# Two-layer network with attention, state-space and pooling mixers and gated feed-forward

A Trainium2 kernel in raw Bass, and a series of changes to it. Each change is traced through the code, then its result is given.

Weight slabs stream from DRAM into `raw` on the sync queue; the Scalar engine rounds each into `whi`, the Vector engine writes the remainder into `wlo`, and the Tensor engine multiplies both with split activations into PSUM. Each compute engine runs its own program in a loop over two layers: projections, a state-space branch in four blocks, attention in four blocks, pooling, merging, layer norm and a gated feed-forward. The Pool queue loads parameters and reshuffles state-space data through `scr_u`, `scr_y` and `toep`. Counting semaphores order the engines, several seeded by Vector memsets at the start, and their thresholds are computed from the loop indices. On the Vector engine, `dve.drain()` orders many dependent instructions against each other.

## The inputs

The reference program's inputs, by name, type and shape:

~~~text
x: float32 [1, 512, 1024]
positions: int32 [1, 512]
w_in: float32 [2, 1024, 5400]
ssm_a_re: float32 [2, 32, 64]
ssm_a_im: float32 [2, 32, 64]
ssm_log_dt: float32 [2, 32]
ssm_b_re: float32 [2, 32, 64, 16]
ssm_b_im: float32 [2, 32, 64, 16]
ssm_c_re: float32 [2, 32, 16, 64]
ssm_c_im: float32 [2, 32, 16, 64]
ssm_d: float32 [2, 512]
ssm_w_glu: float32 [2, 512, 1024]
pool_w: float32 [2, 4, 128, 128]
pool_scale: float32 [2, 512]
cmp_pos: float32 [2, 2, 32, 64]
cmp_w1: float32 [2, 2, 2048, 256]
cmp_b1: float32 [2, 2, 256]
cmp_w2: float32 [2, 2, 256, 64]
w_branch: float32 [2, 3, 512, 1024]
w_out: float32 [2, 1024, 1024]
ln_g: float32 [2, 2, 1024]
ln_b: float32 [2, 2, 1024]
ffn_w_in: float32 [2, 1024, 5632]
ffn_w_out: float32 [2, 2816, 1024]
~~~

## The kernel

This version passes the check below. Parts that the changes do not touch are left out, as marked.

~~~python
import math
from contextlib import ExitStack
import numpy as np
import concourse.bass as bass
from concourse import mybir
D, S, L, P = 1024, 512, 2, 128
KD = D // P
FF = 2816
KF = FF // P
HD, CH, NCMP, CSTR = 64, 256, 31, 16
SG, SC, SN = 32, 16, 64
TAP, NCH = 8, S // 8
GP = SG // 2
ALPHA = (2 * L) ** 0.25
EPS = 1e-5
NEG = -1e30
SCALE = HD ** -0.5
GELU_A, GELU_B = 0.044715, math.sqrt(2.0 / math.pi)
MAGIC = 12582912.0
TWO_PI_1 = 6.28125
TWO_PI_2 = 0.00193500518798828125
TWO_PI_3 = 2 * math.pi - TWO_PI_1 - TWO_PI_2
PI_F = 3.1415925
# ... lines 24 to 28 left out
OGL = OB2 + 4 * NB2
OC = OGL + NGL
OO = OC + 2 * NC
OF = OO + NO
OG = OF + NF
NSLAB = OG + NG
ACT_OUTS = OGL
DGL, DC, DO, DF = 0, 8, 40, 48
DG = DF + 44
DVE_OUTS = DG + 8
SM = {}
# ... lines 40 to 45 left out
NSM = _at
CN = {}
# ... lines 48 to 51 left out
NCN = _at
def build_program(nc, wstream, w1s, smalls, norms, consts, xin, pos, out):
    f32, f32r, i32 = mybir.dt.float32, mybir.dt.float32r, mybir.dt.int32
    ACT = mybir.ActivationFunctionType
    ALU = mybir.AluOpType
    AX = mybir.AxisListType
    ds = bass.ds
    ADD, SUB, MUL, MAX, MIN = ALU.add, ALU.subtract, ALU.mult, ALU.max, ALU.min
    scr_u = nc.dram_tensor("scratch_u", (P, SC // 2 * NCH), f32).ap()
    scr_y = nc.dram_tensor("scratch_y", (P, SC // 2 * NCH), f32).ap()
    base = -(-nc.sbuf_base // 32) * 32
    used = {}
    def place(name, at, shape, dt=f32):
        n = 1
        for d in shape[1:]:
            n *= d
        used[name] = (at, at + n)
        return nc.alloc_sbuf_tensor_at(name, shape, dt, offset=base + 4 * at)
    top = [0]
    def own(name, shape, dt=f32):
        n = 1
        for d in shape[1:]:
            n *= d
        n = -(-n // 8) * 8
        t = place(name, top[0], shape, dt)
        top[0] += n
        return t
# ... lines 79 to 85 left out
    big_at = top[0]
    top[0] += 2 * KF * S
    hh = place("hh", big_at, [P, KF, S], f32r)
    hl = place("hl", big_at + KF * S, [P, KF, S], f32r)
    gates = place("gates", big_at, [P, 16, S])
    r1 = place("r1", big_at, [P, KD, S])
# ... lines 92 to 99 left out
    ys_at = top[0]
    ysh = own("ysh", [P, 4, S], f32r)
    ysl = own("ysl", [P, 4, S], f32r)
    mgh = place("mgh", ys_at, [P, KD, S], f32r)
    mgl = place("mgl", xf_at, [P, KD, S], f32r)
    cos_t = own("cos_t", [P, S])
    sin_t = own("sin_t", [P, S])
    kv_at = top[0]
    kro = own("kro", [P, 2, S])
    vtok = own("vtok", [P, 2, 4, P])
    toep = own("toep", [P, 8, P])
    sm = own("sm", [P, NSM])
    nrm = own("nrm", [P, L, 32])
    cn = own("cn", [P, NCN])
    kct = own("kct", [P, NCMP])
    vct = own("vct", [32, 2, HD])
    gq = own("gq", [P, 4, 24])
    tiny = own("tiny", [P, 64])
    pa = place("pa", big_at + 8192, [P, 10, S])
    at = big_at + 8192 + 10 * S
    def more(name, shape):
        nonlocal at
        t = place(name, at, shape)
        at += -(-int(np.prod(shape[1:])) // 8) * 8
        return t
# ... lines 125 to 188 left out
    with ctx:
        ps = ctx.enter_context(nc.psum_tensor("ps", [P, 8, S], f32))
        def sem(name):
            return ctx.enter_context(nc.semaphore(name))
# ... lines 193 to 220 left out
        r_ready, rt_psum, stats_done, var_ready, sd_ready, ln_bc, ln_psum, ln_norm, ln_x = (
            sem(n) for n in ("r_ready", "rt_psum", "stats_done", "var_ready", "sd_ready", "ln_bc", "ln_psum", "ln_norm", "ln_x"))
        ff_tanh, ff_raw, ff_hi, ff_ready = sem("ff_tanh"), sem("ff_raw"), sem("ff_hi"), sem("ff_ready")
        r_kept, out_done = sem("r_kept"), sem("out_done")
        block = ctx.enter_context(nc.Block())
        def smv(name, *shape):
            a, b = SM[name]
            v = sm[:, a:b]
            if len(shape) == 2:
                v = v.rearrange("p (a b) -> p a b", a=shape[0])
            return v
        def cnv(name):
            a, b = CN[name]
            return cn[:, a:b]
        def bc(ap, axis, n):
            v = ap.unsqueeze(axis)
            shape = list(v.shape)
            shape[axis] = n
            return v.to_broadcast(shape)
        @block.sync
        def _(sp):
            with sp.Fori(0, L * NSLAB // 2) as h:
                for s in range(2):
                    sp.wait_ge(lo_ready, h * 2 + (s + 1))
                    sp.dma_start(raw[:, s, :], wstream[ds(h * 2 + s, 1), :, :].rearrange("a p n -> p (a n)"))\
                        .then_inc(raw_loaded[s], 16)
            sp.wait_ge(lo_ready, L * NSLAB + 1)
            sp.dma_start(raw[:, 0, :], wstream[L * NSLAB - 1, :, :]).then_inc(raw_loaded[0], 16)
            sp.wait_ge(x_ready, 4 + 8 * L)
            sp.dma_start(out, xf[:, :, :]).then_inc(out_done, 16)
            sp.wait_ge(out_done, 16)
        @block.gpsimd
        def _(pool):
            def wait(signal, value):
                pool.wait_ge(signal, value)
                pool.wait_ge(toep_zero, 1)
            pool.dma_start(xf[:, :, :], xin).then_inc(x_in, 16)
            pool.dma_start(cn[:, :], consts).then_inc(consts_in, 16)
            pool.dma_start(nrm[:, :, :], norms).then_inc(consts_in, 16)
            pool.dma_start(kro[:, 0, :].bitcast(i32), pos.partition_broadcast(P)).then_inc(consts_in, 16)
            pool.memset(toep[:, :, :], 0.0).then_inc(toep_zero, 1)
            pool.wait_ge(toep_zero, 1)
            with pool.Fori(0, L) as l:
                wait(mix_ready, l * 4)
                pool.dma_start(sm[:, :], smalls[ds(l, 1), :, :].rearrange("a p n -> p (a n)")).then_inc(small_in, 16)
                wait(dve_out_freed, l * DVE_OUTS + 4)
                for j in range(2):
                    pool.dma_start(w1[:, j, :], w1s[ds(l * 2 + j, 1), :, :].rearrange("a p n -> p (a n)")).then_inc(w1_in[j], 16)
                for j in range(2):
                    wait(z_perm, l * 2 + (j + 1))
                    for e in range(2):
                        for h in range(2):
                            pool.dma_start(z2[64 * e:64 * e + 64, j, h, :], zpm[64 * h:64 * h + 64, j, e, :]).then_inc(z2_in[j], 16)
                with pool.Fori(0, 4) as j:
                    b = l * 4 + j
                    wait(ubl_ready, b + 1)
                    for t in range(TAP):
                        pool.dma_start(scr_u[SC * t:SC * t + SC, :].rearrange("c (g n) -> g c n", n=NCH), ubl[:, t, :]).then_inc(u_stored, 16)
                    wait(u_stored, (b + 1) * 128)
                    pool.dma_start(u8[:, :, :].rearrange("p g n -> p (g n)"), scr_u).then_inc(u8_in, 16)
                    wait(ka_ready, b + 1)
                    for t in range(TAP):
                        pool.dma_start(toep[SC * t:SC * t + SC, :, SC * t:P], kam[:, :, 0:P - SC * t]).then_inc(toep_in, 16)
                    wait(y8_ready, b + 1)
                    pool.dma_start(scr_y, y8[:, :, :].rearrange("p g n -> p (g n)")).then_inc(y_stored, 16)
                    wait(y_stored, b * 16 + 16)
                    for t in range(TAP):
                        pool.dma_start(yfm[:, t, :], scr_y[SC * t:SC * t + SC, :].rearrange("c (g n) -> g c n", n=NCH)).then_inc(yfm_in, 16)
        @block.tensor
        def _(pe):
            def products(bank, slot, blocks, hi, lo, first=True, last=True):
                for i, (blk, k) in enumerate(blocks):
                    wh = whi[:, slot, blk * P:blk * P + P]
                    wl = wlo[:, slot, blk * P:blk * P + P]
                    pe.matmul(ps[:, bank, :], wh, hi[:, k, :], start=first and i == 0, stop=False)
                    pe.matmul(ps[:, bank, :], wh, lo[:, k, :], start=False, stop=False)
                    m = pe.matmul(ps[:, bank, :], wl, hi[:, k, :], start=False, stop=last and i == len(blocks) - 1)
                return m
            all_k = [(k, k) for k in range(KD)]
            def x_slab(h, c, bank, freed, o):
                pe.wait_ge(lo_ready, h * 2 + (c + 3))
                pe.wait_ge(freed, o)
                products(bank, c % 2, all_k, xh, xl).then_inc(slab_done, 1)
            ident = cnv("ident")
            pe.wait_ge(consts_in, 48)
            with pe.Fori(0, L) as l:
                hl_ = l * (NSLAB // 2)
                ao = l * ACT_OUTS
                do = l * DVE_OUTS
                pe.wait_ge(x_ready, l * 8 + 4)
                pe.wait_ge(small_in, l * 16 + 16)
                pe.wait_ge(dve_out_freed, do + 4)
                wg = smv("wg", KD, 24)
                for t in range(4):
# ... lines 315 to 321 left out
                for i in range(3):
                    pe.wait_ge(act_out_freed, ao + 2 + (i + 1))
                    pe.matmul(ps[:, 4 + i, :], cnv("rot"), pa[:, i, :], start=True, stop=True).then_inc(krot_psum, 1)
                pe.wait_ge(act_out_freed, ao + 2 + 6)
                for v in range(2):
                    for t in range(4):
                        m = pe.transpose(ps[:, 2 + v, P * t:P * t + P], pa[:, 4 + v, P * t:P * t + P], ident)
                    m.then_inc(vtok_psum, 1)
                with pe.Fori(0, NA2 // 2) as i:
                    for c in range(2):
                        x_slab(hl_ + (OA2 // 2) + i, c, c, act_out_freed, ao + OA2 + i * 2 + (c + 1))
                for j in range(2):
                    pe.wait_ge(z_ready, l * 2 + (j + 1))
# ... lines 335 to 354 left out
                with pe.Fori(0, 4) as j:
                    b = l * 4 + j
                    h = hl_ + OB1 // 2 + j
                    for c in range(2):
                        x_slab(h, c, c, act_out_freed, ao + OB1 + j * 2 + (c + 1))
                    pe.wait_ge(mats_ready, b + 1)
                    pe.wait_ge(kc_ready, l + 1)
                    pe.wait_ge(y8_ready, b)
                    for q in range(2):
                        for g in range(4):
                            m = pe.transpose(ps[:, 4 + q, P * g:P * g + P], vmat[:, q, g, :], ident)
                    m.then_inc(vt_psum, 1)
                    for par in range(2):
                        rows = slice(64 * par, 64 * par + 64)
# ... lines 369 to 385 left out
                        for gp in range(4):
                            o = ps[:, 6 + par, gp * NCH:(gp + 1) * NCH]
                            pe.matmul(o, toep[:, 2 * gp + par, :], u8[:, 2 * gp + par, :], start=True, stop=False)
                            pe.matmul(o, wmat[rows, 0, gp, SC:9 * SC], hst[rows, 0, gp, 0:NCH], start=False, stop=False)
                            m = pe.matmul(o, wmat[rows, 1, gp, SC:9 * SC], hst[rows, 1, gp, 0:NCH], start=False, stop=True)
                    m.then_inc(y_psum, 1)
                with pe.Fori(0, 4) as j:
                    b = l * 4 + j
                    h = hl_ + OB2 // 2 + j * 2
                    def slab(c):
                        x_slab(h, c, c % 2, act_out_freed, ao + OB2 + j * 4 + (c + 1))
                    slab(0)
                    slab(1)
                    pe.wait_ge(act_out_freed, ao + OB2 + j * 4 + 3)
                    pe.wait_ge(y8_ready, l * 4 + 4)
                    pe.matmul(ps[:, 6, :], cnv("rot"), qraw[:, :], start=True, stop=True).then_inc(q_rot_psum, 1)
                    slab(2)
                    pe.wait_ge(q_ready, b + 1)
                    for kv in range(2):
                        rows = slice(64 * kv, 64 * kv + 64)
                        for t in range(4):
                            m = pe.matmul(ps[:, 4 + kv, NCMP * t:NCMP * t + NCMP], qro[rows, P * t:P * t + P], kct[rows, :],
                                          start=True, stop=True)
                    m.then_inc(cs_psum, 1)
                    slab(3)
                    def scores(s):
                        kv, t = s // 4, s % 4
                        rows = slice(64 * kv, 64 * kv + 64)
                        n = P * (t + 1)
                        for br in range(2):
                            m = pe.matmul(ps[:, 4 + br, 0:n], qro[rows, P * t:P * t + P], kro[rows, br, 0:n], start=True, stop=True)
                        m.then_inc(s_psum, 1)
                    pe.wait_ge(cs_shift, b + 1)
                    scores(0)
                    pe.wait_ge(cs_ready, b + 1)
                    for i in range(8):
                        m = pe.transpose(ps[0:NCMP, 2 + i // 4, P * (i % 4):P * (i % 4) + P], pc[:, i, :], ident)
                    m.then_inc(cs_tpsum, 1)
                    pe.wait_ge(vtok_ready, l + 1)
                    for s in range(8):
                        kv, t = s // 4, s % 4
                        pe.wait_ge(s_ready, b * 8 + (s + 1))
                        if s == 0:
                            pe.wait_ge(cs_tready, b + 1)
                        for br in range(2):
# ... lines 431 to 447 left out
                pe.wait_ge(o_ready, l * 4 + 5)
                for g in range(4):
                    src = (pla if g % 2 == 0 else plb)[:, g, :]
                    pe.matmul(ps[:, 4 + g, :], wp[:, g, :], src, start=True, stop=True).then_inc(mix_psum, 1)
                four = [(k, k) for k in range(4)]
                four_up = [(4 + k, k) for k in range(4)]
                with pe.Fori(0, NGL // 2) as i:
                    h = hl_ + OGL // 2 + i
                    pe.wait_ge(ys_ready, l * 4 + 4)
                    pe.wait_ge(act_out_freed, ao + ACT_OUTS + 2)
                    for c in range(2):
                        pe.wait_ge(lo_ready, h * 2 + (c + 3))
                        pe.wait_ge(dve_out_freed, do + DGL + i * 4 + (2 * c + 2))
                        products(2 * c, c, four, ysh, ysl)
                        products(2 * c + 1, c, four_up, ysh, ysl).then_inc(slab_done, 1)
                with pe.Fori(0, 2) as i:
                    pe.wait_ge(glu_ready, l * 4 + 4)
                    pe.wait_ge(mix_ready, l * 4 + 4)
                    for c in range(10):
                        q = c % 5
                        h = hl_ + OC // 2 + i * 5
                        first = do + DC + i * 16 + (8 * (c // 5))
                        bank = (0, 2, 0, 1, 2)[q]
                        if q in (2, 3):
                            x_slab(h, c, bank, dve_out_freed, first + (4 + (q - 2) + 1))
                            continue
                        pe.wait_ge(lo_ready, h * 2 + (c + 3))
                        pe.wait_ge(dve_out_freed, first + {0: 2, 1: 4, 4: 8}[q])
                        hi, lo = {0: (glh, gll), 1: (plh, pll), 4: (nsh, nsl)}[q]
                        products(bank, c % 2, four, hi, lo)
                        products(bank + 1, c % 2, four_up, hi, lo).then_inc(slab_done, 1)
                def to_tokens(rbuf, m, count):
                    pe.wait_ge(r_ready, count + 1)
                    pe.wait_ge(stats_done, count + 1)
                    for t in range(4):
                        x = pe.transpose(ps[:, 4 + m % 2, P * t:P * t + P], rbuf[:, m, P * t:P * t + P], ident)
                    x.then_inc(rt_psum, 1)
                def spread(n):
                    pe.wait_ge(ln_bc, n + 1)
                    for w in range(2):
                        for t in range(4):
                            x = pe.transpose(ps[:, 6 + w, P * t:P * t + P], lnbc[:, w, t, :], ident)
                    x.then_inc(ln_psum, 1)
                pe.wait_ge(mg_ready, l * 4 + 4)
                for c in range(NO):
                    pe.wait_ge(lo_ready, (hl_ + OO // 2) * 2 + (c + 3))
                    pe.wait_ge(dve_out_freed, do + DO + (c + 1))
                    products(c % 4, c % 2, all_k, mgh, mgl).then_inc(slab_done, 1)
                    if c:
# ... lines 497 to 499 left out
                with pe.Fori(0, NF // 4) as i:
                    for c in range(4):
                        h = hl_ + OF // 2 + i * 2
                        pe.wait_ge(lo_ready, h * 2 + (c + 3))
                        pe.wait_ge(dve_out_freed, do + DF + i * 4 + (c + 1))
                        for k in range(KD):
                            if c == 0 and k % 2 == 0:
                                pe.wait_ge(x_ready, l * 8 + (4 + k // 2 + 1))
                            m = products(c, c % 2, [(k, k)], xh, xl, k == 0, k == KD - 1)
                        m.then_inc(slab_done, 1)
                with pe.Fori(0, 4) as i:
                    pe.wait_ge(ff_ready, l * KF + KF)
                    for o in range(2):
                        for q in range(3):
                            c = 3 * o + q
                            pe.wait_ge(lo_ready, (hl_ + OG // 2 + i * 3) * 2 + (c + 3))
                            if q == 0:
                                pe.wait_ge(dve_out_freed, do + DG + i * 2 + (o + 3))
                            blocks = [(k, 8 * q + k) for k in range(min(8, KF - 8 * q))]
                            products(o, c % 2, blocks, hh, hl, q == 0, q == 2).then_inc(slab_done, 1)
                            if q == 0 and o == 1:
# ... lines 521 to 524 left out
        def _(act):
            def split_hi(h, c):
                act.wait_ge(raw_loaded[c % 2], (h + (c // 2 + 1)) * 16)
                act.wait_ge(slab_done, h * 2 + (c + 1))
                act.activation(whi[:, c % 2, :], raw[:, c % 2, :], ACT.Copy).then_inc(hi_ready, 1)
            def slab_out(h, c):
                act.wait_ge(slab_done, h * 2 + (c + 3))
            def ln_part(rbuf, l, w, n):
                act.wait_ge(var_ready, n + 1)
                act.activation(lnrs[:, :], lnrs[:, :], ACT.Sqrt).then_inc(sd_ready, 1)
                for g in range(4):
                    act.wait_ge(ln_norm, n * 4 + (g + 1))
                    for m in (2 * g, 2 * g + 1):
                        gain = nrm[:, ds(l, 1), 16 * w + m]
                        shift = nrm[:, ds(l, 1), 16 * w + 8 + m]
                        act.activation(xh[:, m, :], rbuf[:, m, :], ACT.Identity, bias=shift, scale=gain)
                        x = act.activation(rbuf[:, m, :], rbuf[:, m, :], ACT.Identity, bias=shift, scale=gain)
                    x.then_inc(ln_x, 1)
# ... lines 543 to 549 left out
            with act.Fori(0, L) as l:
# ... lines 551 to 553 left out
                def project(n, off, dst):
                    with act.Fori(0, n // 2) as i:
                        h = hl_ + off // 2 + i
                        for c in range(2):
                            split_hi(h, c + 1)
                            slab_out(h, c)
                            act.activation(pa[:, ds(i * 2 + (dst + c), 1), :].rearrange("p a n -> p (a n)"), ps[:, c, :], ACT.Copy)\
                               .then_inc(act_out_freed, 1)
                project(NA1, OA1, 0)
                act.wait_ge(vtok_psum, l * 2 + 2)
                act.activation(vtok[:, :, :, :].rearrange("p v t d -> p (v t d)"), ps[:, 2:4, :].rearrange("p b n -> p (b n)"), ACT.Copy)\
                   .then_inc(vtok_ready, 1)
                project(NA2, OA2, 6)
                act.wait_ge(hid_psum, l + 1)
# ... lines 568 to 580 left out
                with act.Fori(0, 4) as j:
                    b = l * 4 + j
                    h = hl_ + OB1 // 2 + j
                    split_hi(h, 1)
                    slab_out(h, 0)
                    act.activation(upool[:, ds(j, 1), :].rearrange("p a n -> p (a n)"), ps[:, 0, :], ACT.Copy).then_inc(act_out_freed, 1)
                    split_hi(h, 2)
                    slab_out(h, 1)
                    act.activation(gates[:, ds(j, 1), :].rearrange("p a n -> p (a n)"), ps[:, 1, :], ACT.Tanh, scale=0.5).then_inc(act_out_freed, 1)
                    act.wait_ge(vt_psum, b + 1)
                    act.activation(vt[:, :, :, :].rearrange("p q g n -> p (q g n)"), ps[:, 4:6, :].rearrange("p b n -> p (b n)"), ACT.Copy)\
                       .then_inc(vt_ready, 1)
                    act.wait_ge(ka_psum, b + 1)
                    for par in range(2):
                        x = act.activation(kam[:, :, :].rearrange("p (g q) n -> p q g n", q=2)[:, par, :, :],
                                           ps[0:SC, 6 + par, :].rearrange("p (g n) -> p g n", g=4), ACT.Copy)
                    x.then_inc(ka_ready, 1)
                    act.wait_ge(y_psum, b + 1)
                    for par in range(2):
                        x = act.activation(y8[:, :, :].rearrange("p (g q) n -> p q g n", q=2)[:, par, :, :],
                                           ps[:, 6 + par, 0:4 * NCH].rearrange("p (g n) -> p g n", g=4), ACT.Copy)
                    x.then_inc(y8_ready, 1)
                    act.wait_ge(gelu_arg, l * 5 + j + 2)
                    act.activation(ygt[:, :], ygt[:, :], ACT.Tanh, scale=GELU_B).then_inc(gelu_tanh, 1)
                    act.wait_ge(ygelu_ready, b + 1)
                    act.activation(ysh[:, ds(j, 1), :].rearrange("p a n -> p (a n)"), yd[:, :], ACT.Copy, scale=0.5).then_inc(ys_hi, 1)
                with act.Fori(0, 4) as j:
                    b = l * 4 + j
                    h = hl_ + OB2 // 2 + j * 2
                    split_hi(h, 1)
                    slab_out(h, 0)
                    act.wait_ge(q_ready, b)
                    act.activation(qraw[:, :], ps[:, 0, :], ACT.Copy).then_inc(act_out_freed, 1)
                    def gate(c):
                        slab_out(h, c)
                        act.activation(gates[:, ds(j * 3 + (3 + c), 1), :].rearrange("p a n -> p (a n)"), ps[:, c % 2, :], ACT.Tanh, scale=0.5)\
                           .then_inc(act_out_freed, 1)
                    split_hi(h, 2)
                    gate(1)
# ... lines 620 to 625 left out
                    def exps(s):
                        n = P * (s % 4 + 1)
                        act.wait_ge(s_max, b * 8 + (s + 1))
                        for br in range(2):
                            x = act.activation(prob[:, s % 2, br, 0:n], ps[:, 4 + br, 0:n], ACT.Exp, scale=SCALE,
                                               bias=tiny[:, 28 + 8 * (s % 2) + br:29 + 8 * (s % 2) + br],
                                               accum_out=tiny[:, 30 + 8 * (s % 2) + br:31 + 8 * (s % 2) + br])
                        x.then_inc(s_exp, 1)
                    exps(0)
# ... lines 635 to 670 left out
                with act.Fori(0, NF // 4) as i:
                    h = hl_ + OF // 2 + i * 2
                    for c in range(4):
# ... lines 674 to 677 left out
                        else:
                            act.wait_ge(ff_raw, l * KF + i * 2 + (c // 2 + 1))
                            act.activation(hh[:, ds(i * 2 + c // 2, 1), :].rearrange("p a n -> p (a n)"), fb[:, c // 2, :], ACT.Copy, scale=0.5)\
                               .then_inc(ff_hi, 1)
# ... lines 682 to 690 left out
        def _(dve):
            def split_lo(h, c):
                dve.wait_ge(hi_ready, h * 2 + (c + 1))
                dve.tensor_tensor(wlo[:, c % 2, :], raw[:, c % 2, :], whi[:, c % 2, :].bitcast(f32), SUB).then_inc(lo_ready, 1)
            def slab_out(h, c):
                dve.wait_ge(slab_done, h * 2 + (c + 3))
            def tt(o, a, b, op):
                return dve.tensor_tensor(o, a, b, op)
            def cmul(orr, oi, ar, ai, br, bi, t1, t2, conj=False, neg_i=False):
                tt(t1, ar, br, MUL)
                tt(t2, ai, bi, MUL)
                dve.drain()
                tt(orr, t1, t2, ADD if conj else SUB)
                dve.drain()
                tt(t1, ar, bi, MUL)
                tt(t2, ai, br, MUL)
                dve.drain()
                if neg_i:
                    return dve.scalar_tensor_tensor(oi, t1, -1.0, t2, MUL, SUB)
                return tt(oi, t1, t2, SUB if conj else ADD)
# ... lines 711 to 723 left out
            def gelu(y, t, n):
                tt(t, y, y, MUL)
                dve.drain()
                dve.tensor_scalar(t, t, GELU_A, 1.0, MUL, ADD)
                dve.drain()
                tt(t, t, y, MUL).then_inc(gelu_arg, 1)
                dve.wait_ge(gelu_tanh, n + 1)
                return dve.scalar_tensor_tensor(t, t, 1.0, y, ADD, MUL)
            def residual(dst, m, bank, x_m):
                dve.scalar_tensor_tensor(dst, xh[:, x_m, :].bitcast(f32), ALPHA, ps[:, bank, :], MUL, ADD).then_inc(dve_out_freed, 1)
                dve.drain()
                return dve.scalar_tensor_tensor(dst, xl[:, x_m, :].bitcast(f32), ALPHA, dst, MUL, ADD).then_inc(r_ready, 1)
            def stats(m, bank, count):
                dve.wait_ge(rt_psum, count + 1)
                for t in range(4):
                    x = dve.bn_stats(lnst[:, t, m, :], ps[:, bank, P * t:P * t + P])
                x.then_inc(stats_done, 1)
            def ln_part(rbuf, n):
# ... lines 742 to 744 left out
                dve.drain()
                dve.tensor_scalar(lnrs[:, :], lnmv[:, :, 1], EPS, None, ADD).then_inc(var_ready, 1)
                dve.tensor_copy(lnbc[:, 0, :, :], bc(lnmv[:, :, 0], 2, P))
                dve.wait_ge(sd_ready, n + 1)
# ... lines 749 to 752 left out
                for g in range(5):
# ... lines 754 to 758 left out
                    if g:
                        dve.wait_ge(ln_x, n * 4 + g)
                        tt(xl[:, 2 * g - 2:2 * g, :], rbuf[:, 2 * g - 2:2 * g, :], xh[:, 2 * g - 2:2 * g, :].bitcast(f32), SUB).then_inc(x_ready, 1)
            dve.memset(tiny[:, 0:1], 0.0).then_inc(lo_ready, 2)
            dve.memset(tiny[:, 1:2], 0.0).then_inc(slab_done, 2)
            dve.memset(tiny[:, 2:3], 0.0).then_inc(act_out_freed, 2)
            dve.memset(tiny[:, 3:4], 0.0).then_inc(dve_out_freed, 4)
            dve.memset(tiny[:, 4:5], 0.0).then_inc(stats_done, 2)
            dve.memset(tiny[:, 5:6], 0.0).then_inc(o_ready, 1)
            dve.wait_ge(consts_in, 48)
            dve.tensor_copy(kro[:, 1, :], kro[:, 0, :].bitcast(i32))
            dve.drain()
            dve.tensor_scalar(sin_t[:, :], kro[:, 1, :], cnv("inv"), None, MUL)
            dve.drain()
            to_phase(sin_t[:, :], cos_t[:, :], kro[:, 1, :]).then_inc(rope_arg, 1)
            for g in range(4):
# ... lines 775 to 779 left out
            with dve.Fori(0, L) as l:
                hl_ = l * (NSLAB // 2)
                ao = l * ACT_OUTS
                with dve.Fori(0, NA1 // 2) as i:
                    for c in range(2):
                        split_lo(hl_ + i, c + 1)
                dve.wait_ge(qgate_tanh, l + 1)
                dve.tensor_scalar(gq[:, :, :], gq[:, :, :], 1.0, 0.5, ADD, MUL)
                for i in range(3):
                    dve.wait_ge(krot_psum, l * 3 + (i + 1))
# ... lines 790 to 792 left out
                    if i < 2:
                        tt(kro[:, i, :], rt1[:, :], rt2[:, :], ADD).then_inc(krot_done, 1)
                    else:
                        v = "p (m e) -> p m e"
                        tt(zpm[:, 0, :, :].rearrange("p e m -> p m e"), rt1[:, :].rearrange(v, e=2), rt2[:, :].rearrange(v, e=2), ADD)\
                            .then_inc(krot_done, 1)
                    dve.drain()
                dve.memset(tiny[:, 0:1], 0.0).then_inc(z_perm, 1)
                dve.tensor_copy(zpm[:, 1, :, :].rearrange("p e m -> p m e"), pa[:, 3, :].rearrange("p (m e) -> p m e", e=2)).then_inc(z_perm, 1)
                with dve.Fori(0, NA2 // 2) as i:
                    for c in range(2):
# ... lines 804 to 864 left out
                with dve.Fori(0, 4) as j:
                    b = l * 4 + j
                    h = hl_ + OB1 // 2 + j
                    split_lo(h, 1)
                    dve.wait_ge(act_out_freed, ao + 2 + OB1)
                    u = pa[:, ds(j + 6, 1), :].rearrange("p a (n t) -> p (a t) n", t=TAP)
                    dve.tensor_copy(ubl[:, :, :], u).then_inc(ubl_ready, 1)
                    g4 = ds(j * 4, 4)
                    def par_c(name):
                        return smv(name, GP, SC)[:, g4, :]
                    def bch_t(q):
                        return bch[:, q, :, :]
# ... lines 877 to 879 left out
                    def over(tab, q, n):
                        return tab[:, q, :, g4].rearrange("p t g -> p g t").unsqueeze(3).to_broadcast([P, 4, n, SC])
                    def taps(x, n):
                        return x.unsqueeze(2).to_broadcast([P, 4, n, SC])
# ... lines 884 to 911 left out
                    o = ysl[:, ds(j, 1), :].rearrange("p a n -> p (a n)")
                    dve.scalar_tensor_tensor(o, ygt[:, :], 0.5, ysh[:, ds(j, 1), :].rearrange("p a n -> p (a n)").bitcast(f32), MUL, SUB).then_inc(ys_ready, 1)
                with dve.Fori(0, 4) as j:
                    b = l * 4 + j
# ... lines 916 to 921 left out
                    dve.drain()
                    tt(qro[:, :], qt1[:, :], qt2[:, :], ADD).then_inc(q_ready, 1)
                    split_lo(h, 3)
                    dve.wait_ge(cs_psum, b + 1)
# ... lines 926 to 932 left out
                    def max_part(s):
                        t = s % 4
                        dve.wait_ge(s_psum, b * 8 + (s + 1))
                        v = ps[:, 4:6, P * t:P * t + P]
                        tt(v, v, bc(cnv("dmask"), 1, 2), ADD)
                        dve.drain()
                        dve.tensor_reduce(tiny[:, 24:26], ps[:, 4:6, 0:P * (t + 1)], AX.X, MAX)
                        dve.drain()
                        dve.tensor_scalar(tiny[:, 28 + 8 * (s % 2):30 + 8 * (s % 2)], tiny[:, 24:26], -SCALE, None, MUL).then_inc(s_max, 1)
                    split_lo(h, 4)
                    dve.wait_ge(cs_exp, b + 1)
# ... lines 944 to 974 left out
                for k in range(4):
                    w, dst = 1 << k, (pla, plb)[k % 2]
                    tt(dst[:, k:4, w:S], src[:, k:4, w:S], src[:, k:4, 0:S - w], ADD)
                    dve.tensor_copy(dst[:, k:4, 0:w], src[:, k:4, 0:w])
                    dve.drain()
# ... lines 980 to 989 left out
                for g in range(4):
                    dve.wait_ge(mix_hi, l * 4 + (g + 1))
                    dve.scalar_tensor_tensor(pll[:, g, :], ps[:, 4 + g, :], smv("psc")[:, g:g + 1], plh[:, g, :].bitcast(f32), MUL, SUB)\
                       .then_inc(mix_ready, 1)
                with dve.Fori(0, NGL // 2) as i:
                    h = hl_ + OGL // 2 + i
                    for c in range(2):
                        split_lo(h, c + 1)
                        dve.wait_ge(glu_tanh, l * 4 + i * 2 + (c + 1))
                        dve.scalar_tensor_tensor(gv[:, :], gt[:, :], 1.0, ps[:, 2 * c, :], ADD, MUL).then_inc(glu_raw, 1)
                        dve.wait_ge(glu_hi, l * 4 + i * 2 + (c + 1))
                        o = ds(i * 2 + c, 1)
                        dve.scalar_tensor_tensor(gll[:, o, :].rearrange("p a n -> p (a n)"), gv[:, :], 0.5,
                                                 glh[:, o, :].rearrange("p a n -> p (a n)").bitcast(f32), MUL, SUB).then_inc(glu_ready, 1)
                        dve.drain()
                        dve.memset(tiny[:, 0:1], 0.0).then_inc(dve_out_freed, 2)
                with dve.Fori(0, 2) as i:
                    h = hl_ + OC // 2 + i * 5
                    for c in range(10):
                        split_lo(h, c + 1)
                        q, pr = c % 5, c // 5
                        flat = "p b n -> p (b n)"
                        if q in (0, 1):
                            dst = (acc, tmp)[q]
                            dve.drain()
                            slab_out(h, c)
                            dve.scalar_tensor_tensor(dst[:, :, :].rearrange(flat), gates[:, ds(i * 4 + (2 * pr + 8 * q), 2), :].rearrange(flat), 1.0,
                                                     ps[:, 2 * q:2 * q + 2, :].rearrange(flat), ADD, MUL).then_inc(dve_out_freed, 2)
                        if q == 4:
                            slab_out(h, c)
                            dve.wait_ge(mg_tanh, l * 4 + i * 2 + (pr + 1))
                            dve.scalar_tensor_tensor(tmp[:, :, :].rearrange(flat), tg2[:, :, :].rearrange(flat), 1.0,
                                                     ps[:, 2:4, :].rearrange(flat), ADD, MUL).then_inc(dve_out_freed, 4)
                        if q in (1, 4):
                            dve.drain()
                            x = tt(acc[:, :, :], acc[:, :, :], tmp[:, :, :], ADD)
                            dve.drain()
                        if q == 4:
                            x.then_inc(mg_raw, 1)
                            dve.wait_ge(mg_hi, l * 4 + i * 2 + (pr + 1))
                            o = ds(i * 4 + 2 * pr, 2)
                            dve.scalar_tensor_tensor(mgl[:, o, :], acc[:, :, :], 0.5, mgh[:, o, :].bitcast(f32), MUL, SUB).then_inc(mg_ready, 1)
                for c in range(NO):
                    split_lo(hl_ + OO // 2, c + 1)
                    slab_out(hl_ + OO // 2, c)
                    residual(r1[:, c, :], c, c % 4, c)
                    if c:
# ... lines 1037 to 1039 left out
                with dve.Fori(0, NF // 4) as i:
                    h = hl_ + OF // 2 + i * 2
                    for c in range(4):
                        split_lo(h, c + 1)
                        p = c // 2
                        if c % 2 == 0:
                            dve.wait_ge(ff_tanh, l * KF + i * 2 + (p + 1))
                            dve.scalar_tensor_tensor(fa[:, p, :], ft[:, p, :], 1.0, ps[:, c, :], ADD, MUL)
                        else:
                            dve.drain()
                            slab_out(h, c)
                            tt(fb[:, p, :], fa[:, p, :], ps[:, c, :], MUL).then_inc(ff_raw, 1)
                            dve.wait_ge(ff_hi, l * KF + i * 2 + (p + 1))
                            o = ds(i * 2 + p, 1)
                            dve.scalar_tensor_tensor(hl[:, o, :].rearrange("p a n -> p (a n)"), fb[:, p, :], 0.5,
                                                     hh[:, o, :].rearrange("p a n -> p (a n)").bitcast(f32), MUL, SUB).then_inc(ff_ready, 1)
                            dve.drain()
                            dve.memset(tiny[:, 0:1], 0.0).then_inc(dve_out_freed, 2)
                with dve.Fori(0, 4) as i:
                    h = hl_ + OG // 2 + i * 3
                    for o in range(2):
                        for q in range(3):
                            split_lo(h, 3 * o + q + 1)
                        slab_out(h, 3 * o + 2)
                        m1 = ds(i * 2 + o, 1)
                        flat = "p a n -> p (a n)"
                        dve.scalar_tensor_tensor(rst[:, o, :], xh[:, m1, :].rearrange(flat).bitcast(f32), ALPHA, ps[:, o, :], MUL, ADD).then_inc(dve_out_freed, 1)
                        dve.drain()
                        dve.scalar_tensor_tensor(rst[:, o, :], xl[:, m1, :].rearrange(flat).bitcast(f32), ALPHA, rst[:, o, :], MUL, ADD).then_inc(r_ready, 1)
                    for o in range(2):
                        n = l * 16 + 8 + i * 2 + o
# ... lines 1071 to 1076 left out
def packed(v):
# ... lines 1078 to 1081 left out
    def chunks(w, cols):
        return w[:, cols].reshape(-1, P, len(cols)).transpose(1, 0, 2)
    for l in range(L):
        n = 0
        def put(*parts):
            nonlocal n
            at = 0
            for part in parts:
                stream[l, n, :, at:at + part.shape[1], :] = part
                at += part.shape[1]
            n += 1
        def cols(a):
            return np.arange(a, a + P)
# ... lines 1095 to 1127 left out
    def fill(name, x):
        a, b = SM[name]
        sm[:, :, a:b] = x.reshape(L, P, b - a)
    def by_state(x):
        return np.moveaxis(x.reshape(L, GP, 2 * SN, *x.shape[3:]), 1, 2)
# ... lines 1133 to 1153 left out
    def const(name, x):
        a, b = CN[name]
        cn[:, a:b] = x.reshape(P, b - a)
# ... lines 1157 to 1174 left out
    const("inv", np.tile(inv, 4))
# ... lines 1176 to 1178 left out
def kernel(**inputs):
    import concourse.bacc as bacc
    from concourse.bass_utils import run_bass_kernel_spmd
    arrays = {k: np.ascontiguousarray(a) for k, a in packed({k: np.asarray(a) for k, a in inputs.items()}).items()}
    nc = bacc.Bacc("TRN2", target_bir_lowering=False, num_devices=1)
    args = {k: nc.dram_tensor(k, a.shape, mybir.dt.from_np(a.dtype), kind="ExternalInput").ap() for k, a in arrays.items()}
    out = nc.dram_tensor("out", (P, KD, S), mybir.dt.float32, kind="ExternalOutput").ap()
    build_program(nc, out=out, **args)
    r = run_bass_kernel_spmd(nc, [arrays], core_ids=[0])
    y = r.results[0]["out"]
    return np.ascontiguousarray(y.transpose(1, 0, 2).reshape(D, S).T)[None]
~~~

## The check

Each version is built for the chip and then run in the instruction-level simulator with its race detector on. The run must end, and the outputs must be finite and agree with the reference within bounds. A version can fail by a data race (a PSUM bank conflict among them), a semaphore race, a deadlock, NaN or inf, wrong values, a read of memory that it has not written, or a refusal by the build. The simulator fills memory that was never written with NaN and refuses most reads of bytes that still belong to an earlier tile.

## Change 1, to the kernel above

~~~diff
--- before.py
+++ after.py
@@ -115,6 +115,7 @@
     vct = own("vct", [32, 2, HD])
     gq = own("gq", [P, 4, 24])
     tiny = own("tiny", [P, 64])
+    carry = own("carry", [1, 8])
     pa = place("pa", big_at + 8192, [P, 10, S])
     at = big_at + 8192 + 10 * S
     def more(name, shape):
@@ -252,16 +253,18 @@
         @block.gpsimd
         def _(pool):
             def wait(signal, value):
+                pool.drain()
                 pool.wait_ge(signal, value)
-                pool.wait_ge(toep_zero, 1)
+                pool.tensor_tensor(carry[:, 0:1], carry[:, 1:2], carry[:, 1:2], ADD)
             pool.dma_start(xf[:, :, :], xin).then_inc(x_in, 16)
             pool.dma_start(cn[:, :], consts).then_inc(consts_in, 16)
             pool.dma_start(nrm[:, :, :], norms).then_inc(consts_in, 16)
             pool.dma_start(kro[:, 0, :].bitcast(i32), pos.partition_broadcast(P)).then_inc(consts_in, 16)
             pool.memset(toep[:, :, :], 0.0).then_inc(toep_zero, 1)
-            pool.wait_ge(toep_zero, 1)
+            pool.memset(carry[:, :], 0.0).then_inc(toep_zero, 1)
+            pool.wait_ge(toep_zero, 2)
             with pool.Fori(0, L) as l:
-                wait(mix_ready, l * 4)
+                wait(mix_ready, l * 4 + 1)
                 pool.dma_start(sm[:, :], smalls[ds(l, 1), :, :].rearrange("a p n -> p (a n)")).then_inc(small_in, 16)
                 wait(dve_out_freed, l * DVE_OUTS + 4)
                 for j in range(2):
@@ -359,7 +362,7 @@
                         x_slab(h, c, c, act_out_freed, ao + OB1 + j * 2 + (c + 1))
                     pe.wait_ge(mats_ready, b + 1)
                     pe.wait_ge(kc_ready, l + 1)
-                    pe.wait_ge(y8_ready, b)
+                    pe.wait_ge(y8_ready, b + 1)
                     for q in range(2):
                         for g in range(4):
                             m = pe.transpose(ps[:, 4 + q, P * g:P * g + P], vmat[:, q, g, :], ident)
@@ -397,10 +400,10 @@
                     slab(0)
                     slab(1)
                     pe.wait_ge(act_out_freed, ao + OB2 + j * 4 + 3)
-                    pe.wait_ge(y8_ready, l * 4 + 4)
+                    pe.wait_ge(y8_ready, l * 4 + 5)
                     pe.matmul(ps[:, 6, :], cnv("rot"), qraw[:, :], start=True, stop=True).then_inc(q_rot_psum, 1)
                     slab(2)
-                    pe.wait_ge(q_ready, b + 1)
+                    pe.wait_ge(q_ready, b + 2)
                     for kv in range(2):
                         rows = slice(64 * kv, 64 * kv + 64)
                         for t in range(4):
@@ -462,7 +465,7 @@
                         products(2 * c + 1, c, four_up, ysh, ysl).then_inc(slab_done, 1)
                 with pe.Fori(0, 2) as i:
                     pe.wait_ge(glu_ready, l * 4 + 4)
-                    pe.wait_ge(mix_ready, l * 4 + 4)
+                    pe.wait_ge(mix_ready, l * 4 + 5)
                     for c in range(10):
                         q = c % 5
                         h = hl_ + OC // 2 + i * 5
@@ -609,7 +612,7 @@
                     h = hl_ + OB2 // 2 + j * 2
                     split_hi(h, 1)
                     slab_out(h, 0)
-                    act.wait_ge(q_ready, b)
+                    act.wait_ge(q_ready, b + 1)
                     act.activation(qraw[:, :], ps[:, 0, :], ACT.Copy).then_inc(act_out_freed, 1)
                     def gate(c):
                         slab_out(h, c)
@@ -765,6 +768,9 @@
             dve.memset(tiny[:, 3:4], 0.0).then_inc(dve_out_freed, 4)
             dve.memset(tiny[:, 4:5], 0.0).then_inc(stats_done, 2)
             dve.memset(tiny[:, 5:6], 0.0).then_inc(o_ready, 1)
+            dve.memset(tiny[:, 6:7], 0.0).then_inc(mix_ready, 1)
+            dve.memset(tiny[:, 7:8], 0.0).then_inc(y8_ready, 1)
+            dve.memset(tiny[:, 8:9], 0.0).then_inc(q_ready, 1)
             dve.wait_ge(consts_in, 48)
             dve.tensor_copy(kro[:, 1, :], kro[:, 0, :].bitcast(i32))
             dve.drain()
~~~

The change adds a `carry` buffer with a drain and an add around each Pool wait, seeds `mix_ready`, `y8_ready` and `q_ready` with one, and raises several wait thresholds. Two things are to be checked: whether `wait(y8_ready, b + 1)` holds the store to `scr_y` until block b's `y8` is written, and whether `wait(mix_ready, l * 4 + 1)` keeps `sm` intact until the preceding layer's last read.

The Scalar engine writes `y8` with two activations per block, and the second carries `x.then_inc(y8_ready, 1)`. The new `dve.memset(tiny[:, 7:8], 0.0).then_inc(y8_ready, 1)` adds one at the start, so the count is b + 1 before block b's write and b + 2 after it. The Pool still asks for `wait(y8_ready, b + 1)`.

At l = 0, j = 0 it asks for 1, and the seed alone gives 1. The store from `y8` into `scr_y` then follows the eight `toep` DMAs with no order against any `y8` write. The Scalar engine's first write waits at `act.wait_ge(y_psum, b + 1)`, behind matmuls that multiply by that same `toep`. The DMA therefore reads bytes into which no `y8` has been written.

The Vector engine raises `mix_ready` four times per layer, in the instructions that read `smv("psc")[:, g:g + 1]`. With the seed, l * 4 + 1 counts all four of every preceding layer, so this wait keeps `sm` intact.

Verdict: it reads memory that it has not written, or goes out of bounds.

Result: the version read memory that it had not written, or went out of bounds.

~~~text
RuntimeError: Attempt to read data for sbuf tensor y8_100 (id: 57) accessed memory that's potentially conflicting with
  - w1_59 (line 69, 
~~~

## Change 2, to the kernel above

~~~diff
--- before.py
+++ after.py
@@ -389,6 +389,7 @@
                             pe.matmul(o, wmat[rows, 0, gp, SC:9 * SC], hst[rows, 0, gp, 0:NCH], start=False, stop=False)
                             m = pe.matmul(o, wmat[rows, 1, gp, SC:9 * SC], hst[rows, 1, gp, 0:NCH], start=False, stop=True)
                     m.then_inc(y_psum, 1)
+                pe.wait_ge(vtok_ready, l + 1)
                 with pe.Fori(0, 4) as j:
                     b = l * 4 + j
                     h = hl_ + OB2 // 2 + j * 2
@@ -421,7 +422,6 @@
                     for i in range(8):
                         m = pe.transpose(ps[0:NCMP, 2 + i // 4, P * (i % 4):P * (i % 4) + P], pc[:, i, :], ident)
                     m.then_inc(cs_tpsum, 1)
-                    pe.wait_ge(vtok_ready, l + 1)
                     for s in range(8):
                         kv, t = s // 4, s % 4
                         pe.wait_ge(s_ready, b * 8 + (s + 1))
@@ -451,10 +451,10 @@
                     pe.matmul(ps[:, 4 + g, :], wp[:, g, :], src, start=True, stop=True).then_inc(mix_psum, 1)
                 four = [(k, k) for k in range(4)]
                 four_up = [(4 + k, k) for k in range(4)]
+                pe.wait_ge(ys_ready, l * 4 + 4)
+                pe.wait_ge(act_out_freed, ao + ACT_OUTS + 2)
                 with pe.Fori(0, NGL // 2) as i:
                     h = hl_ + OGL // 2 + i
-                    pe.wait_ge(ys_ready, l * 4 + 4)
-                    pe.wait_ge(act_out_freed, ao + ACT_OUTS + 2)
                     for c in range(2):
                         pe.wait_ge(lo_ready, h * 2 + (c + 3))
                         pe.wait_ge(dve_out_freed, do + DGL + i * 4 + (2 * c + 2))
~~~

The change moves the Tensor engine's `vtok_ready` wait ahead of its loop and hoists the `ys_ready` and `act_out_freed` waits out of the GLU loop. Two things are to be checked: whether `vtok_ready` can reach `l + 1` without work that the Tensor engine issues after the new wait, and whether single waits before the loop cover every iteration's reads of `ysh` and `ysl`.

`vtok_ready` rises once per layer, on the activation that copies `ps[:, 2:4, :]` into `vtok`. That activation waits at `act.wait_ge(vtok_psum, l * 2 + 2)`, and both increments come from transposes that the Tensor engine issues before its state-space loop. On the Scalar engine's strict FIFO queue it stands ahead of every `y8` write of the layer, and the last state-space trip has already passed `pe.wait_ge(y8_ready, b)` with b = l * 4 + 3. The moved wait depends on no later Tensor work, closes no circle, and covers all four trips behind it.

The Vector engine writes `ysl` in four blocks per layer, each adding one to `ys_ready` and reading the matching block of `ysh`. The threshold `l * 4 + 4` thus names all four blocks, and `ao + ACT_OUTS + 2` contains neither `i` nor `c`. These counts only rise, so the second of the two GLU trips was repeating a condition that the first had met. The waits that do change with `i`, on `lo_ready` and `dve_out_freed`, stay inside the loop.

Verdict: it passes the check.

Result: the version passed the check.

## Change 3, to the kernel above

~~~diff
--- before.py
+++ after.py
@@ -115,6 +115,7 @@
     vct = own("vct", [32, 2, HD])
     gq = own("gq", [P, 4, 24])
     tiny = own("tiny", [P, 64])
+    carry = own("carry", [1, 8])
     pa = place("pa", big_at + 8192, [P, 10, S])
     at = big_at + 8192 + 10 * S
     def more(name, shape):
@@ -252,14 +253,16 @@
         @block.gpsimd
         def _(pool):
             def wait(signal, value):
+                pool.drain()
                 pool.wait_ge(signal, value)
-                pool.wait_ge(toep_zero, 1)
+                pool.tensor_tensor(carry[:, 0:1], carry[:, 1:2], carry[:, 1:2], ADD)
             pool.dma_start(xf[:, :, :], xin).then_inc(x_in, 16)
             pool.dma_start(cn[:, :], consts).then_inc(consts_in, 16)
             pool.dma_start(nrm[:, :, :], norms).then_inc(consts_in, 16)
             pool.dma_start(kro[:, 0, :].bitcast(i32), pos.partition_broadcast(P)).then_inc(consts_in, 16)
             pool.memset(toep[:, :, :], 0.0).then_inc(toep_zero, 1)
-            pool.wait_ge(toep_zero, 1)
+            pool.memset(carry[:, :], 0.0).then_inc(toep_zero, 1)
+            pool.wait_ge(toep_zero, 2)
             with pool.Fori(0, L) as l:
                 wait(mix_ready, l * 4)
                 pool.dma_start(sm[:, :], smalls[ds(l, 1), :, :].rearrange("a p n -> p (a n)")).then_inc(small_in, 16)
@@ -1001,7 +1004,6 @@
                         o = ds(i * 2 + c, 1)
                         dve.scalar_tensor_tensor(gll[:, o, :].rearrange("p a n -> p (a n)"), gv[:, :], 0.5,
                                                  glh[:, o, :].rearrange("p a n -> p (a n)").bitcast(f32), MUL, SUB).then_inc(glu_ready, 1)
-                        dve.drain()
                         dve.memset(tiny[:, 0:1], 0.0).then_inc(dve_out_freed, 2)
                 with dve.Fori(0, 2) as i:
                     h = hl_ + OC // 2 + i * 5
~~~

The change adds a `carry` buffer with a drain and an add around each Pool wait, and removes the Vector drain before the GLU loop's memset. Two things are to be checked: whether `dve_out_freed` rises only after all reads of banks `2 * c` and `2 * c + 1` finish, and whether each access to `gv` is ordered against the next iteration's write to it.

The Vector engine's only bank read in this loop is the instruction that writes `gv` from `ps[:, 2 * c, :]` and raises `glu_raw`. The wait on `glu_hi` stands between it and the memset. The instruction beside the removed drain reads `gv` and `glh`, both in SBUF, so the removal uncovers no bank read.

`gv` is a single buffer, read for `gll` in step c and overwritten in step c + 1. What remains between them is the memset, `split_lo` and a wait on `glu_tanh`, which announces `gt`. The read raises `glu_ready`, but the Tensor engine waits on that only after the loop. The next slab brings no order either: at i = 0, c = 1 it needs `dve_out_freed` at do + 4, which the seed of 4 already gives, and `lo_ready` at h * 2 + 4, reached by step 0's split ahead of `gv`.

The overwrite is unordered against the read, a data race. Two Vector ops stand between them in a strict FIFO queue, but neither a wait on the read nor a drain does, and the race detector asks for one.

Verdict: it fails with a data race.

Result: the version failed with a data race.

~~~text
RaceCondition: Single-core race (core 0)
WRITE(gv_127) without proper synchronization with prior op READ(gv_127) which is DVE instruction #687, but this WRITE is only synchronized with DVE instructions through #686.
Prior Instruction I-4186 : DVE TensorScalarPtr out=[dt.float32r@gll_65_set:R[DVE_tmp_4184][[2048, 128], [1, 512]]] in=[dt.float32@gv_127_set:[[512, 128], [1, 512]], 0.5, dt.float32@glh_64_set:R[DVE_tmp_4187][[2048, 128], [1, 512]]] op0=AluOpType.mult reverse0=False op1=AluOpType.subtract reverse1=False apply_transpose=False is_tensor_scalar_addr=False is_scalar_tensor_tensor=True is_tensor_tensor_scan=False negate_second_output=False  update:S[glu_ready]++1
[cut]
~~~

## Change 4, on top of change 2

~~~diff
--- before.py
+++ after.py
@@ -251,39 +251,35 @@
             sp.wait_ge(out_done, 16)
         @block.gpsimd
         def _(pool):
-            def wait(signal, value):
-                pool.wait_ge(signal, value)
-                pool.wait_ge(toep_zero, 1)
             pool.dma_start(xf[:, :, :], xin).then_inc(x_in, 16)
             pool.dma_start(cn[:, :], consts).then_inc(consts_in, 16)
             pool.dma_start(nrm[:, :, :], norms).then_inc(consts_in, 16)
             pool.dma_start(kro[:, 0, :].bitcast(i32), pos.partition_broadcast(P)).then_inc(consts_in, 16)
             pool.memset(toep[:, :, :], 0.0).then_inc(toep_zero, 1)
-            pool.wait_ge(toep_zero, 1)
             with pool.Fori(0, L) as l:
-                wait(mix_ready, l * 4)
+                pool.wait_ge(mix_ready, l * 4)
                 pool.dma_start(sm[:, :], smalls[ds(l, 1), :, :].rearrange("a p n -> p (a n)")).then_inc(small_in, 16)
-                wait(dve_out_freed, l * DVE_OUTS + 4)
+                pool.wait_ge(dve_out_freed, l * DVE_OUTS + 4)
                 for j in range(2):
                     pool.dma_start(w1[:, j, :], w1s[ds(l * 2 + j, 1), :, :].rearrange("a p n -> p (a n)")).then_inc(w1_in[j], 16)
                 for j in range(2):
-                    wait(z_perm, l * 2 + (j + 1))
+                    pool.wait_ge(z_perm, l * 2 + (j + 1))
                     for e in range(2):
                         for h in range(2):
                             pool.dma_start(z2[64 * e:64 * e + 64, j, h, :], zpm[64 * h:64 * h + 64, j, e, :]).then_inc(z2_in[j], 16)
                 with pool.Fori(0, 4) as j:
                     b = l * 4 + j
-                    wait(ubl_ready, b + 1)
+                    pool.wait_ge(ubl_ready, b + 1)
                     for t in range(TAP):
                         pool.dma_start(scr_u[SC * t:SC * t + SC, :].rearrange("c (g n) -> g c n", n=NCH), ubl[:, t, :]).then_inc(u_stored, 16)
-                    wait(u_stored, (b + 1) * 128)
+                    pool.wait_ge(u_stored, (b + 1) * 128)
                     pool.dma_start(u8[:, :, :].rearrange("p g n -> p (g n)"), scr_u).then_inc(u8_in, 16)
-                    wait(ka_ready, b + 1)
+                    pool.wait_ge(ka_ready, b + 1)
                     for t in range(TAP):
                         pool.dma_start(toep[SC * t:SC * t + SC, :, SC * t:P], kam[:, :, 0:P - SC * t]).then_inc(toep_in, 16)
-                    wait(y8_ready, b + 1)
+                    pool.wait_ge(y8_ready, b + 1)
                     pool.dma_start(scr_y, y8[:, :, :].rearrange("p g n -> p (g n)")).then_inc(y_stored, 16)
-                    wait(y_stored, b * 16 + 16)
+                    pool.wait_ge(y_stored, b * 16 + 16)
                     for t in range(TAP):
                         pool.dma_start(yfm[:, t, :], scr_y[SC * t:SC * t + SC, :].rearrange("c (g n) -> g c n", n=NCH)).then_inc(yfm_in, 16)
         @block.tensor
@@ -460,9 +456,9 @@
                         pe.wait_ge(dve_out_freed, do + DGL + i * 4 + (2 * c + 2))
                         products(2 * c, c, four, ysh, ysl)
                         products(2 * c + 1, c, four_up, ysh, ysl).then_inc(slab_done, 1)
+                pe.wait_ge(glu_ready, l * 4 + 4)
+                pe.wait_ge(mix_ready, l * 4 + 4)
                 with pe.Fori(0, 2) as i:
-                    pe.wait_ge(glu_ready, l * 4 + 4)
-                    pe.wait_ge(mix_ready, l * 4 + 4)
                     for c in range(10):
                         q = c % 5
                         h = hl_ + OC // 2 + i * 5
@@ -507,8 +503,8 @@
                                 pe.wait_ge(x_ready, l * 8 + (4 + k // 2 + 1))
                             m = products(c, c % 2, [(k, k)], xh, xl, k == 0, k == KD - 1)
                         m.then_inc(slab_done, 1)
+                pe.wait_ge(ff_ready, l * KF + KF)
                 with pe.Fori(0, 4) as i:
-                    pe.wait_ge(ff_ready, l * KF + KF)
                     for o in range(2):
                         for q in range(3):
                             c = 3 * o + q
@@ -1001,7 +997,6 @@
                         o = ds(i * 2 + c, 1)
                         dve.scalar_tensor_tensor(gll[:, o, :].rearrange("p a n -> p (a n)"), gv[:, :], 0.5,
                                                  glh[:, o, :].rearrange("p a n -> p (a n)").bitcast(f32), MUL, SUB).then_inc(glu_ready, 1)
-                        dve.drain()
                         dve.memset(tiny[:, 0:1], 0.0).then_inc(dve_out_freed, 2)
                 with dve.Fori(0, 2) as i:
                     h = hl_ + OC // 2 + i * 5
@@ -1010,9 +1005,8 @@
                         q, pr = c % 5, c // 5
                         flat = "p b n -> p (b n)"
                         if q in (0, 1):
+                            slab_out(h, c)
                             dst = (acc, tmp)[q]
-                            dve.drain()
-                            slab_out(h, c)
                             dve.scalar_tensor_tensor(dst[:, :, :].rearrange(flat), gates[:, ds(i * 4 + (2 * pr + 8 * q), 2), :].rearrange(flat), 1.0,
                                                      ps[:, 2 * q:2 * q + 2, :].rearrange(flat), ADD, MUL).then_inc(dve_out_freed, 2)
                         if q == 4:
@@ -1023,7 +1017,6 @@
                         if q in (1, 4):
                             dve.drain()
                             x = tt(acc[:, :, :], acc[:, :, :], tmp[:, :, :], ADD)
-                            dve.drain()
                         if q == 4:
                             x.then_inc(mg_raw, 1)
                             dve.wait_ge(mg_hi, l * 4 + i * 2 + (pr + 1))
@@ -1046,14 +1039,12 @@
                             dve.wait_ge(ff_tanh, l * KF + i * 2 + (p + 1))
                             dve.scalar_tensor_tensor(fa[:, p, :], ft[:, p, :], 1.0, ps[:, c, :], ADD, MUL)
                         else:
-                            dve.drain()
                             slab_out(h, c)
                             tt(fb[:, p, :], fa[:, p, :], ps[:, c, :], MUL).then_inc(ff_raw, 1)
                             dve.wait_ge(ff_hi, l * KF + i * 2 + (p + 1))
                             o = ds(i * 2 + p, 1)
                             dve.scalar_tensor_tensor(hl[:, o, :].rearrange("p a n -> p (a n)"), fb[:, p, :], 0.5,
                                                      hh[:, o, :].rearrange("p a n -> p (a n)").bitcast(f32), MUL, SUB).then_inc(ff_ready, 1)
-                            dve.drain()
                             dve.memset(tiny[:, 0:1], 0.0).then_inc(dve_out_freed, 2)
                 with dve.Fori(0, 4) as i:
                     h = hl_ + OG // 2 + i * 3
~~~

The change drops the Pool `wait` helper and its `toep_zero` waits, hoists Tensor engine waits out of two loops, and removes several Vector drains. Two things are to be checked: whether the memset of `toep` is ordered before the DMAs into `toep` and the matmuls reading it, and whether `fa` is completely written before the multiply into `fb` reads it.

`pool.memset(toep[:, :, :], 0.0).then_inc(toep_zero, 1)` clears all 128 rows. In block 0 the DMA with t = 0 writes rows 0 to 15 of the same tile over all 128 columns, and the matmuls read the whole tile, zeros included. Every wait on `toep_zero` in the Pool block is gone. The line before the DMAs is `pool.wait_ge(ka_ready, b + 1)`, raised when the Scalar engine has copied `kam` out of PSUM, which touches no `toep`. The Trainium skill's GPSIMD page states that a Pool instruction's completion gates what waits on its semaphore and does not hold back the next Pool instruction. The DMA's write is therefore unordered against the memset's write: a data race.

`fa` is a second fault. Its instruction raises no semaphore, and slab 1 needs `lo_ready` at h * 2 + 4, reached by `split_lo(h, 1)` ahead of `fa`. With the drain gone nothing orders the multiply's read. `gv` loses its drain likewise. Both lie behind layer 0's first state-space block, so `toep` is met first.

Verdict: it fails with a data race.

Result: the version failed with a data race.

~~~text
RaceCondition: Single-core race (core 0)
WRITE(toep_75) without proper synchronization with prior op WRITE(toep_75) which is Pool instruction #9, but this WRITE is only synchronized with Pool instructions through #4. The current op is SDMA packets on SWDGE queue 0 (qPoolDynamic) engines 0,1,2,3,4,5,6,7,8,9,10,11,12,13,14,15 (#24 on engine 0).
Prior Instruction I-177 :  PL Memset out=[dt.float32@toep_75_set:[[1024, 128], [1, 1024]]] mode=Const constant=0  update:S[toep_zero]++1
Current Instruction I-245 :  PL DMACopy wait:S[ka_ready]>=R[Pool_tmp_229] out=[dt.float32@toep_75_set:[[1024, 16], [1, 1024]]] in=[dt.float32@kam_107_set:[[1024, 16], [1, 1024]]] queue=qPoolDynamic mode=Copy oob_is_err=True cce_op=AluOpType.bypass single_packet=False ant_dge_precooked=False  update:S[toep_in]+=16
~~~

## Change 5, to the kernel above

~~~diff
--- before.py
+++ after.py
@@ -115,6 +115,7 @@
     vct = own("vct", [32, 2, HD])
     gq = own("gq", [P, 4, 24])
     tiny = own("tiny", [P, 64])
+    carry = own("carry", [1, 8])
     pa = place("pa", big_at + 8192, [P, 10, S])
     at = big_at + 8192 + 10 * S
     def more(name, shape):
@@ -252,16 +253,18 @@
         @block.gpsimd
         def _(pool):
             def wait(signal, value):
+                pool.drain()
                 pool.wait_ge(signal, value)
-                pool.wait_ge(toep_zero, 1)
+                pool.tensor_tensor(carry[:, 0:1], carry[:, 1:2], carry[:, 1:2], ADD)
             pool.dma_start(xf[:, :, :], xin).then_inc(x_in, 16)
             pool.dma_start(cn[:, :], consts).then_inc(consts_in, 16)
             pool.dma_start(nrm[:, :, :], norms).then_inc(consts_in, 16)
             pool.dma_start(kro[:, 0, :].bitcast(i32), pos.partition_broadcast(P)).then_inc(consts_in, 16)
             pool.memset(toep[:, :, :], 0.0).then_inc(toep_zero, 1)
-            pool.wait_ge(toep_zero, 1)
+            pool.memset(carry[:, :], 0.0).then_inc(toep_zero, 1)
+            pool.wait_ge(toep_zero, 2)
             with pool.Fori(0, L) as l:
-                wait(mix_ready, l * 4)
+                wait(mix_ready, l * 4 + 1)
                 pool.dma_start(sm[:, :], smalls[ds(l, 1), :, :].rearrange("a p n -> p (a n)")).then_inc(small_in, 16)
                 wait(dve_out_freed, l * DVE_OUTS + 4)
                 for j in range(2):
@@ -281,7 +284,7 @@
                     wait(ka_ready, b + 1)
                     for t in range(TAP):
                         pool.dma_start(toep[SC * t:SC * t + SC, :, SC * t:P], kam[:, :, 0:P - SC * t]).then_inc(toep_in, 16)
-                    wait(y8_ready, b + 1)
+                    wait(y8_ready, b + 2)
                     pool.dma_start(scr_y, y8[:, :, :].rearrange("p g n -> p (g n)")).then_inc(y_stored, 16)
                     wait(y_stored, b * 16 + 16)
                     for t in range(TAP):
@@ -359,7 +362,7 @@
                         x_slab(h, c, c, act_out_freed, ao + OB1 + j * 2 + (c + 1))
                     pe.wait_ge(mats_ready, b + 1)
                     pe.wait_ge(kc_ready, l + 1)
-                    pe.wait_ge(y8_ready, b)
+                    pe.wait_ge(y8_ready, b + 1)
                     for q in range(2):
                         for g in range(4):
                             m = pe.transpose(ps[:, 4 + q, P * g:P * g + P], vmat[:, q, g, :], ident)
@@ -397,10 +400,10 @@
                     slab(0)
                     slab(1)
                     pe.wait_ge(act_out_freed, ao + OB2 + j * 4 + 3)
-                    pe.wait_ge(y8_ready, l * 4 + 4)
+                    pe.wait_ge(y8_ready, l * 4 + 5)
                     pe.matmul(ps[:, 6, :], cnv("rot"), qraw[:, :], start=True, stop=True).then_inc(q_rot_psum, 1)
                     slab(2)
-                    pe.wait_ge(q_ready, b + 1)
+                    pe.wait_ge(q_ready, b + 2)
                     for kv in range(2):
                         rows = slice(64 * kv, 64 * kv + 64)
                         for t in range(4):
@@ -462,7 +465,7 @@
                         products(2 * c + 1, c, four_up, ysh, ysl).then_inc(slab_done, 1)
                 with pe.Fori(0, 2) as i:
                     pe.wait_ge(glu_ready, l * 4 + 4)
-                    pe.wait_ge(mix_ready, l * 4 + 4)
+                    pe.wait_ge(mix_ready, l * 4 + 5)
                     for c in range(10):
                         q = c % 5
                         h = hl_ + OC // 2 + i * 5
@@ -765,6 +768,9 @@
             dve.memset(tiny[:, 3:4], 0.0).then_inc(dve_out_freed, 4)
             dve.memset(tiny[:, 4:5], 0.0).then_inc(stats_done, 2)
             dve.memset(tiny[:, 5:6], 0.0).then_inc(o_ready, 1)
+            dve.memset(tiny[:, 6:7], 0.0).then_inc(mix_ready, 1)
+            dve.memset(tiny[:, 7:8], 0.0).then_inc(y8_ready, 1)
+            dve.memset(tiny[:, 8:9], 0.0).then_inc(q_ready, 1)
             dve.wait_ge(consts_in, 48)
             dve.tensor_copy(kro[:, 1, :], kro[:, 0, :].bitcast(i32))
             dve.drain()
~~~

The change adds a `carry` buffer with a drain and an add around each Pool wait, seeds `mix_ready`, `y8_ready` and `q_ready` with one, and raises several thresholds. Two things are to be checked: whether `wait(y8_ready, b + 2)` holds the store to `scr_y` until block b's `y8` is written, and whether `act.wait_ge(q_ready, b)` keeps `qraw` intact until the previous block's reads finish.

The Scalar engine adds one to `y8_ready` per block, on the second of two `y8` activations in a strict FIFO queue, and the seed adds one. The count is b + 1 before block b's write and b + 2 after it, so `wait(y8_ready, b + 2)` holds the store until block b is written.

`act.wait_ge(q_ready, b)` keeps its number, so under the seed it asks for only b - 1 real increments and leaves block b - 1 out. The line ahead of it is `slab_out(h, 0)`, which needs `slab_done` at h * 2 + 3: the seed of 2 plus h * 2 + 1 slabs, the last being slab 0 of block b. The Tensor engine issues that slab after block b - 1's `q_ready` wait, there b + 1, meaning the seed plus b adds into `qro`. The `dve.drain()` before that add ends the earlier Vector reads. The `rot` product also precedes the slab, and the Trainium skill's TensorE page states that matmuls complete in program order. `qraw` is free when it is overwritten.

Verdict: it passes the check.

Result: the version passed the check.

## Change 6, on top of change 5

~~~diff
--- before.py
+++ after.py
@@ -264,7 +264,7 @@
             pool.memset(carry[:, :], 0.0).then_inc(toep_zero, 1)
             pool.wait_ge(toep_zero, 2)
             with pool.Fori(0, L) as l:
-                wait(mix_ready, l * 4 + 1)
+                wait(mix_ready, l * 4)
                 pool.dma_start(sm[:, :], smalls[ds(l, 1), :, :].rearrange("a p n -> p (a n)")).then_inc(small_in, 16)
                 wait(dve_out_freed, l * DVE_OUTS + 4)
                 for j in range(2):
@@ -612,7 +612,7 @@
                     h = hl_ + OB2 // 2 + j * 2
                     split_hi(h, 1)
                     slab_out(h, 0)
-                    act.wait_ge(q_ready, b)
+                    act.wait_ge(q_ready, b + 1)
                     act.activation(qraw[:, :], ps[:, 0, :], ACT.Copy).then_inc(act_out_freed, 1)
                     def gate(c):
                         slab_out(h, c)
~~~

The change lowers the Pool wait on `mix_ready` from `l * 4 + 1` to `l * 4` and raises the Scalar engine's `q_ready` wait from `b` to `b + 1`. Two things are to be checked: whether the `mix_ready` wait keeps `sm` intact until the preceding layer's last read of it, and whether the `q_ready` wait keeps `qraw` intact until the previous block's reads finish.

The Vector engine raises `mix_ready` four times per layer, in the `pll` instructions, each reading `smv("psc")[:, g:g + 1]` and the product in bank 4 + g. With the seed of one, layer 0 ends at 5. At l = 1 the line `wait(mix_ready, l * 4)` asks for 4, which is the seed plus g = 0, 1 and 2. The Pool's earlier waits belong to layer 0's state-space loop or come before it, ahead of the mixing. So the DMA into `sm[:, :]` can start while the g = 3 instruction, which reads `smv("psc")[:, 3:4]`, and the fourth product with `wp[:, g, :]` before it are still open. Layer 1's parameters land over layer 0's last reads: a data race on `sm`.

The Vector engine raises `q_ready` once per block, so `act.wait_ge(q_ready, b + 1)` means the seed plus b, through block b - 1. The `dve.drain()` ahead of that add ends earlier Vector reads. `slab_out(h, 0)` needs a slab issued after block b - 1's `rot` product, and matmuls complete in program order. `qraw` stays intact.

Verdict: it fails with a data race.

Result: the version failed with a data race.

~~~text
RaceCondition: Single-core race (core 0)
WRITE(sm_76) without proper synchronization with prior op READ(sm_76) which is PE instruction #1675, but this WRITE is only synchronized with PE instructions through #1674. The current op is SDMA packets on SWDGE queue 0 (qPoolDynamic) engines 0,1,2,3,4,5,6,7,8,9,10,11,12,13,14,15 (#119 on engine 0).
Prior Instruction I-1124 :  PE Matmult out=[dt.float32@ps_set+3584:[[4096, 128], [1, 512]]] in=[dt.float32@plb_125_set+1536:[[2048, 128], [1, 512]], dt.float32@sm_76_set+1660:[[2076, 128], [1, 128]]] start_tensor_calc=True stop_tensor_calc=True tile_size=(128, 128) tile_position=(0, 0)  update:S[mix_psum]++1
[cut]
~~~
